# A change to a kernel

A Trainium2 kernel in Tile. Each change is traced through the code before it is run; then its result is given, and at the end why.

## The inputs

From the reference program:

~~~python
D_MODEL = 2048
BATCH = 1
SEQ = 256
DEPTH = 2
N_MIXERS = 2
N_HGRN_LAYERS = (DEPTH + N_MIXERS - 1) // N_MIXERS
N_NSA_LAYERS = DEPTH // N_MIXERS
RMS_EPS = 1e-6
HGRN_HEAD_DIM = 128
HGRN_HEADS = D_MODEL // HGRN_HEAD_DIM
HGRN_WIDTH = HGRN_HEADS * HGRN_HEAD_DIM
HGRN_CHUNK = 64
NSA_HEAD_DIM = 128
NSA_HEADS = D_MODEL // NSA_HEAD_DIM
NSA_KV_GROUPS = 4
NSA_HPG = NSA_HEADS // NSA_KV_GROUPS
NSA_WIDTH = NSA_HEADS * NSA_HEAD_DIM
NSA_KV_WIDTH = NSA_KV_GROUPS * NSA_HEAD_DIM
N_BRANCH = 3
CMP_BLOCK = 32
CMP_STRIDE = 16
SEL_BLOCK = 64
N_SELECT = 16
WINDOW = 512
PHI_HIDDEN = 128
Q_BLOCK = 32
NSA_PROJ_SIZES = (NSA_WIDTH,) + (NSA_KV_WIDTH,) * 6 + (NSA_HEADS * N_BRANCH, NSA_WIDTH)
NSA_PROJ = sum(NSA_PROJ_SIZES)
NUM_BUCKETS = 32
MAX_DISTANCE = 128
NEG_INF = -1e30
FORCE_SCORE = 1e9
kernel_name = "hybrid_hgrn2_nsa_interleaved"
_first_inputs = setup_inputs
_narrow_inputs = setup_inputs
~~~

The reference program's inputs, by name, type and shape:

~~~text
x: float32 [1, 256, 2048]
norm_gains: float32 [2, 2048]
final_gain: float32 [2048]
rel_bias: float32 [32, 16]
hgrn_lb: float32 [3, 2048]
hgrn_w_in: float32 [1, 2048, 8192]
hgrn_head_gain: float32 [1, 128]
hgrn_w_out: float32 [1, 2048, 2048]
nsa_w_in: float32 [1, 2048, 7216]
nsa_pe_k: float32 [1, 32, 128]
nsa_pe_v: float32 [1, 32, 128]
nsa_phi_k_w1: float32 [1, 4096, 128]
nsa_phi_k_b1: float32 [1, 128]
nsa_phi_k_w2: float32 [1, 128, 128]
nsa_phi_v_w1: float32 [1, 4096, 128]
nsa_phi_v_b1: float32 [1, 128]
nsa_phi_v_w2: float32 [1, 128, 128]
nsa_w_out: float32 [1, 2048, 2048]
~~~

## The kernel

This version passes the check below. Parts that the changes do not touch are left out, as marked.

~~~python
from contextlib import ExitStack
import concourse.bass as bass
import concourse.tile as tile
from concourse import mybir
from concourse._compat import with_exitstack
from concourse.masks import make_identity
F32 = mybir.dt.float32
F32R = mybir.dt.float32r
I32 = mybir.dt.int32
U32 = mybir.dt.uint32
AF = mybir.ActivationFunctionType
ALU = mybir.AluOpType
AX = mybir.AxisListType
P = 128
D = 2048
S = 256
KT = D // P
NH = 16
HD = 128
G = 4
EPS = 1e-6
NEG = -1e30
PIECE = 1024
RAW_BUFS = 6
SPLIT_BUFS = 4
LOAD_AHEAD = 8
SPLIT_AHEAD = 4
BIAS_BUFS = 2
SILU_SLOT = (2, 1, 2, 0)
CMP_BLOCK = 32
CMP_STRIDE = 16
NCMP = (S - CMP_BLOCK) // CMP_STRIDE + 1
QSCALE = HD ** -0.5
BUCKETS = 32
T5_LO = [0, 1, 2, 3, 4, 5, 6, 7, 8, 9, 10, 11, 12, 13, 14, 15]
T5_LO += [min(n for n in range(16, 129) if n ** 16 >= 16 ** 16 * 8 ** k) for k in range(16)]
C_Q, C_KC, C_VC, C_KS, C_VS, C_KW, C_VW, C_GATE, C_Z = 0, 2048, 2560, 3072, 3584, 4096, 4608, 5120, 5168
@with_exitstack
def kernel_body(ctx: ExitStack, tc: tile.TileContext, x, norm_gains, final_gain, rel_bias,
# ... lines 40 to 44 left out
    w_in1, w_out1, w_in2, w_out2 = hgrn_w_in[0], hgrn_w_out[0], nsa_w_in[0], nsa_w_out[0]
    const = ctx.enter_context(tc.tile_pool(name="const", bufs=1))
    dram = ctx.enter_context(tc.tile_pool(name="dram", bufs=1, space=bass.MemoryType.DRAM))
    raws = ctx.enter_context(tc.tile_pool(name="raws", bufs=RAW_BUFS))
    splits = ctx.enter_context(tc.tile_pool(name="splits", bufs=SPLIT_BUFS))
    psm = ctx.enter_context(tc.tile_pool(name="psm", bufs=4, space=bass.MemoryType.PSUM))
    psa = ctx.enter_context(tc.tile_pool(name="psa", bufs=4, space=bass.MemoryType.PSUM))
    ypool = ctx.enter_context(tc.tile_pool(name="ypool", bufs=1))
    ctx.enter_context(tc.manual_schedule())
    def main_bank():
        return psm.tile([P, 512], F32, tag="main", name="mainps")
    def aux_bank():
        return psa.tile([P, 512], F32, tag="aux", name="auxps")
    gn = const.tile([32, P], F32, name="gn")
    nc.scalar.dma_start(gn, norm_gains.rearrange("a (h d) -> (a h) d", d=P))
    ident = const.tile([P, P], F32, name="ident")
    make_identity(nc, ident)
    nc.scalar.activation(ident[:, 0:1], ident[:, 0:1], AF.Identity)
    mhalf = const.tile([P, 8], F32, name="mhalf")
    nc.gpsimd.memset(mhalf, -0.5)
    def rstd_of(dst, ssq, n):
        nc.gpsimd.tensor_scalar(dst, ssq, 1.0 / n, EPS, op0=ALU.mult, op1=ALU.add)
        nc.gpsimd.tensor_tensor(dst, dst, mhalf[:, :dst.shape[-1]], op=ALU.pow)
    def bcast_rows(dst, scaled, rstd):
        yield
        tp = aux_bank()
        for tt in range(2):
            nc.tensor.transpose(tp[:, tt * P:(tt + 1) * P], rstd[:, tt:tt + 1].to_broadcast([P, P]), ident)
        yield
        nc.vector.tensor_copy(dst, tp[:, :S])
        nc.vector.tensor_scalar(scaled, tp[:, :S], QSCALE, None, op0=ALU.mult)
    plan = []
    loaded, parts = {}, {}
    steps = []
    state = {"load": 0, "hi": 0, "lo": 0}
    def per_piece(ncols):
        return max(1, PIECE // ncols)
    def add_own(load, fn, done=None):
        plan.append((dict(load=load, fn=fn, done=done, before=None), None, bool(done)))
    def add_chunk(w, c0, ncols, kind, src, done=None, before=None, late=False, extra=None, cuts=None):
        n = max(1, PIECE // ncols)
        if cuts is None:
            cuts = [list(range(k, min(k + n, KT))) for k in range(0, KT, n)]
        ch = dict(w=w, c0=c0, n=ncols, kind=kind, src=src, done=done, before=before, late=late)
        for i, kts in enumerate(cuts):
            plan.append((ch, kts, i == len(cuts) - 1))
            for more in (extra or {}).get(i, ()):
                more()
    def emit_load(i):
        ch, kts, _ = plan[i]
        raw = raws.tile([P, PIECE], F32, tag="raw", name="raw")
        if ch is None or "load" in ch:
            (kts if ch is None else ch["load"])(raw)
            return raw
        n = ch["n"]
        nc.sync.dma_start(raw[:, :len(kts) * n].rearrange("p (k c) -> p k c", c=n),
                          ch["w"][kts[0] * P:(kts[-1] + 1) * P, ch["c0"]:ch["c0"] + n]
                          .rearrange("(k p) c -> p k c", p=P))
        return raw
    def emit_hi(i):
        ch, kts, _ = plan[i]
        raw = loaded.pop(i)
        if ch is None:
            return None
        m = PIECE if kts is None else len(kts) * ch["n"]
        hi = splits.tile([P, PIECE], F32R, tag="hi", name="hi")
        nc.scalar.copy(hi[:, :m], raw[:, :m])
        return raw, hi
    def emit_lo(i):
        ch, kts, _ = plan[i]
        if ch is None:
            return
        m = PIECE if kts is None else len(kts) * ch["n"]
        raw, hi = parts[i]
        lo = splits.tile([P, PIECE], F32R, tag="lo", name="lo")
        nc.vector.tensor_sub(lo[:, :m], raw[:, :m], hi[:, :m].bitcast(F32))
        if kts is None:
            parts[i] = hi, lo
            return
        parts[i] = [t[:, :m].rearrange("p (k c) -> p k c", c=ch["n"]) for t in (hi, lo)]
    def mm3(dst, ah, al, bh, bl, first, last):
        for n, (a, b) in enumerate(((ah, bh), (ah, bl), (al, bh))):
            nc.tensor.matmul(dst, a, b, start=first and n == 0, stop=last and n == 2, skip_group_check=True)
    def emit_products(i, between=None):
        ch, kts, last = plan[i]
        if kts is None:
            ch["fn"](*parts.pop(i))
            return
        n = ch["n"]
        ah, al = ch["src"]
        if kts[0] == 0:
            if ch["kind"] == "t":
                ch["ps"] = [main_bank() for _ in range(n // P)]
            elif 2 * n <= 512 and not ch["late"]:
                ps = main_bank()
                ch["ps"] = [ps[:, :n], ps[:, n:2 * n]]
            else:
                ch["ps"] = [main_bank()[:, :n] for _ in range(2)]
            ch["one"] = ch["kind"] == "n" and 2 * n <= 512 and not ch["late"]
            ch["held"] = []
        def feature_major(f, k, hv, lv):
            fs, ps = slice(f * P, (f + 1) * P), ch["ps"][f]
            nc.tensor.matmul(ps, hv[:, fs], xx[:, k].rearrange("p a t -> p (a t)"), start=k == 0, stop=False,
                             skip_group_check=True)
            nc.tensor.matmul(ps[:, S:], lv[:, fs], xh[:, k], start=False, stop=k == KT - 1, skip_group_check=True)
        def token_major(k, hv, lv, tts):
            for tt in tts:
                ts = slice(tt * P, (tt + 1) * P)
                mm3(ch["ps"][tt], ah[:, k, ts], al[:, k, ts], hv, lv, k == 0 and (tt == 0 or not ch["one"]),
                    k == KT - 1)
        hv, lv = parts.pop(i)
        if ch["late"] and kts[0] * n >= PIECE:
            ch["held"] += [(k, hv[:, j], lv[:, j]) for j, k in enumerate(kts)]
            if last:
                for tt in range(2):
                    for k, h, l in ch["held"]:
                        token_major(k, h, l, (tt,))
                    ch["late"](tt, ch["ps"][tt])
            return
        if ch["kind"] == "t":
            for f in range(n // P):
                for j, k in enumerate(kts):
                    feature_major(f, k, hv[:, j], lv[:, j])
                if f == 1 and between:
                    between()
            return
        for j, k in enumerate(kts):
            token_major(k, hv[:, j], lv[:, j], (0, 1))
    def run(gen, delay=0):
        def late():
            for _ in range(2 * delay):
                yield
            yield from gen
        steps.append(late())
    def advance():
        for g in list(steps):
            try:
                next(g)
            except StopIteration:
                steps.remove(g)
    def drain():
        while steps:
            advance()
    def beyond(i, ahead):
        while ahead > 0 and i < len(plan):
            ahead -= plan[i][0] is not None
            i += 1
        return i
    def prefetch(i, ahead):
        n = len(plan)
        while state["hi"] < beyond(i, ahead):
            parts[state["hi"]] = emit_hi(state["hi"])
            state["hi"] += 1
        while state["lo"] < beyond(i, ahead - 1):
            emit_lo(state["lo"])
            state["lo"] += 1
        while state["load"] < min(n, i + LOAD_AHEAD, state["lo"] + RAW_BUFS):
            loaded[state["load"]] = emit_load(state["load"])
            state["load"] += 1
    def start_piece(i):
        while state["hi"] <= min(i, len(plan) - 1):
            j = state["hi"]
            ch, kts, _ = plan[j]
            if ch and ch["before"]:
                ch["before"](kts)
            prefetch(j, 1)
            while state["lo"] <= j:
                emit_lo(state["lo"])
                state["lo"] += 1
            prefetch(j, 0)
    def flush():
        start_piece(2)
        finished = None
        for i, (ch, kts, last) in enumerate(plan):
            starting = ch is not None and ch["before"]
            if ch is not None:
# ... lines 221 to 223 left out
                advance()
            if not starting:
                prefetch(i, SPLIT_AHEAD)
            if ch is None:
                continue
            emit_products(i, (lambda: start_piece(i + 3)) if starting else None)
            if last and ch["done"]:
                finished = lambda ch=ch: ch["done"](ch.get("ps"))
            advance()
    x1_dram = dram.tile([S, D], F32, name="x1_dram")
    brev_dram = dram.tile([P, NH, 384], F32, name="brev_dram")
    ctxs = {n: ExitStack() for n in ("xg", "start")}
    xgp = ctxs["xg"].enter_context(tc.tile_pool(name="xgp", bufs=1))
    xx = xgp.tile([P, KT, 2, S], F32R, name="xx")
    xh, xl = xx[:, :, 0], xx[:, :, 1]
    yh = ypool.tile([P, KT, S], F32R, name="yh")
    yl = ypool.tile([P, KT, S], F32R, name="yl")
    rstd0 = const.tile([P, 2], F32, name="rstd0")
    rstd1 = const.tile([P, 2], F32, name="rstd1")
    rbc = const.tile([P, S], F32, name="rbc")
    rbcq = const.tile([P, S], F32, name="rbcq")
    pcol = const.tile([P, 2, P], F32, name="pcol")
    gcol = const.tile([P, 32], F32, name="gcol")
    lb = const.tile([P, NH], F32, name="lb")
    oml = const.tile([P, NH], F32, name="oml")
    masks = const.tile([P, 6, 32], U32, name="masks")
    rowmask = const.tile([P, 1], F32, name="rowmask")
# ... lines 251 to 253 left out
    hgain = pcol[:, 0, 48:49]
    def gather(ps, outs):
        outs = [o[:, a * S:(a + 1) * S] for o in outs for a in range(2)]
        for p, o in zip(ps, outs):
            nc.scalar.copy(o, p[:, S:])
        for p, o in zip(ps, outs):
            nc.vector.tensor_add(o, p[:, :S], o)
    flat = lambda ap: ap.rearrange("p a t -> p (a t)")
    sp = ctxs["start"].enter_context(tc.tile_pool(name="start", bufs=1))
    xt = sp.tile([P, 2, D], F32, name="xt")
    ssqp = sp.tile([P, 2, 4], F32, name="ssqp")
    ssq = sp.tile([P, 2], F32, name="ssq")
    junk = sp.tile([P, 512], F32, name="junk")
    def load_x(c):
        cs = slice(c * 256, (c + 1) * 256)
        nc.sync.dma_start(xt[:, :, cs], x_rows[:, cs].rearrange("(t p) c -> p t c", p=P))
    def split_x(kts):
        if kts[0] % 2:
            return
# ... lines 273 to 285 left out
    def norm_x():
        for _ in range(3):
            yield
        for c in range(4):
            for tt in range(2):
                nc.scalar.activation(junk, xt[:, tt, c * 512:(c + 1) * 512], AF.Square,
                                     accum_out=ssqp[:, tt, c:c + 1])
                yield
                yield
        nc.vector.reduce_sum(ssq, ssqp, axis=AX.X)
        rstd_of(rstd0, ssq, D)
    prow = sp.tile([P, 2, P], F32, name="prow")
    brev = const.tile([NH, 384], F32, name="brev")
    rb = sp.tile([BUCKETS, NH], F32, name="rb")
    def setup():
        si = sp.tile([P, 32], I32, name="si")
        ti = sp.tile([P, 32], I32, name="ti")
        nc.gpsimd.iota(si, pattern=[[0, 32]], base=0, channel_multiplier=1)
        nc.gpsimd.iota(ti, pattern=[[1, 32]], base=0, channel_multiplier=0)
        pidx = sp.tile([P, 1], F32, name="pidx")
        nc.gpsimd.iota(pidx, pattern=[[0, 1]], base=0, channel_multiplier=1, allow_small_or_imprecise_dtypes=True)
        thr = sp.tile([P, 7, 32], F32, name="thr")
        for l in range(7):
            nc.gpsimd.memset(thr[:, l], float(2 ** l // 2))
        bk = sp.tile([BUCKETS, 256], F32, name="bk")
        for b in range(BUCKETS):
            n0, n1 = T5_LO[b], (T5_LO[b + 1] if b + 1 < BUCKETS else 256)
            nc.gpsimd.memset(bk[:, 256 - n1:256 - n0], float(b))
        nc.gpsimd.memset(brev[:, 256:], NEG)
        for _ in range(6):
            yield
        nc.vector.tensor_scalar(si, si, 31, None, op0=ALU.bitwise_and)
        xi = sp.tile([P, 32], I32, name="xi")
        nc.vector.tensor_tensor(xi, si, ti, op=ALU.bitwise_xor)
        nc.vector.tensor_scalar(rowmask, pidx, float(CMP_BLOCK - 1), None, op0=ALU.is_ge)
        oneh = sp.tile([BUCKETS, 256], F32, name="oneh")
        nc.vector.tensor_scalar(oneh, bk, pidx[:BUCKETS], None, op0=ALU.is_equal)
        gt = sp.tile([P, 32], F32, name="gt")
        nc.vector.tensor_tensor(gt, ti, si, op=ALU.is_ge)
        xf = sp.tile([P, 32], F32, name="xf")
# ... lines 326 to 328 left out
        cg = sp.tile([P, 7, 32], F32, name="cg")
        nc.vector.tensor_tensor(cg, xf[:, None, :].to_broadcast([P, 7, 32]), thr, op=ALU.is_ge)
        nc.vector.tensor_mul(cg, cg, gt[:, None, :].to_broadcast([P, 7, 32]))
        mf = sp.tile([P, 6, 32], F32, name="mf")
# ... lines 333 to 336 left out
        yield
        pp = aux_bank()
        for i in range(2):
            nc.tensor.transpose(pp[:, i * P:(i + 1) * P], prow[:, i, :], ident)
        nc.tensor.matmul(pp[:NH, 256:512], rb, oneh, start=True, stop=True)
        yield
        nc.vector.tensor_copy(pcol.rearrange("p a b -> p (a b)"), pp[:, :2 * P])
        nc.vector.tensor_copy(brev[:, :256], pp[:NH, 256:512])
        yield
        lb3 = pcol[:, 0, 0:48].rearrange("p (a h) -> p a h", a=3)
        lbm = sp.tile([P, NH], F32, name="lbm")
        lbe = sp.tile([P, 3, NH], F32, name="lbe")
        nc.vector.tensor_max(lbm, lb3[:, 0], lb3[:, 1])
        nc.vector.tensor_max(lbm, lbm, lb3[:, 2])
        nc.vector.tensor_sub(lbe, lb3, lbm[:, None, :].to_broadcast([P, 3, NH]))
        yield
        nc.scalar.activation(lbe, lbe, AF.Exp)
        lbs = sp.tile([P, NH], F32, name="lbs")
# ... lines 355 to 358 left out
        nc.vector.tensor_mul(lb, lbe[:, 0], lbs)
        nc.vector.tensor_scalar(oml, lb, -1.0, 1.0, op0=ALU.mult, op1=ALU.add)
    def store_bias():
        for i in range(4):
            hs = slice(4 * i, 4 * i + 4)
            nc.gpsimd.dma_start(brev_dram[:, hs].rearrange("p h j -> h p j"),
                                brev[hs, None, :].to_broadcast([4, P, 384]))
            for _ in range(4):
                yield
    HG = {}
    def f_done(ps):
        for a in range(2):
            HG["F", a] = HG["pool"].tile([P, 512], F32, tag=f"Fg{a}", name="Fg")
            HG["K", a] = HG["pool"].tile([P, 512], F32, tag=f"Kg{a}", name="Kg")
        gather(ps, [HG["K", a] for a in range(2)])
    def f_of(s):
        for a in range(2):
            nc.vector.tensor_mul(pair(HG["K", a]), pair(HG["K", a]), rb2)
        yield
        yield
        for a in range(2):
            nc.scalar.activation(HG["F", a], HG["K", a], AF.Sigmoid)
            nc.scalar.activation(HG["K", a], HG["K", a], AF.Sigmoid, scale=-1.0)
            yield
            yield
        for a in range(2):
            Fg, Kg = HG["F", a], HG["K", a]
            for h in range(2):
                hs = slice(h * S, (h + 1) * S)
                c = 4 * s + 2 * a + h
                nc.vector.tensor_scalar(Fg[:, hs], Fg[:, hs], oml[:, c:c + 1], lb[:, c:c + 1],
                                        op0=ALU.mult, op1=ALU.add)
                nc.vector.tensor_scalar(Kg[:, hs], Kg[:, hs], oml[:, c:c + 1], None, op0=ALU.mult)
            yield
            yield
    def q_done(ps):
        for a in range(2):
            HG["Q", a] = HG["pool"].tile([P, 2, 512], F32, tag=f"QQ{a}", name="QQ")
        gather(ps, [HG["Q", a][:, 0] for a in range(2)])
        for a in range(2):
            nc.vector.tensor_mul(pair(HG["Q", a][:, 0]), pair(HG["Q", a][:, 0]), rbq2)
    def v_done(ps):
        vt = HG["pool"].tile([P, 2, 512], F32, tag="vt", name="vt")
        for tt in range(2):
            nc.scalar.activation(vt[:, tt], ps[tt], AF.Copy, scale=rstd0[:, tt:tt + 1])
        HG["v"] = vt
    def z_done(ps):
        sz = HG["pool"].tile([P, 2, 512], F32, tag="sz", name="sz")
        for tt in range(2):
            nc.scalar.activation(sz[:, tt], ps[tt], AF.Silu, scale=rstd0[:, tt:tt + 1])
        HG["z"] = sz
    def scores_of(a):
# ... lines 411 to 413 left out
        TT = HG["pool"].tile([P, 512], F32, tag=f"TT{a}", name="TT")
# ... lines 415 to 417 left out
        for l, h in enumerate((1, 2, 4, 8, 16, 32, 64, 128)):
# ... lines 419 to 445 left out
            if h < 128:
# ... lines 447 to 452 left out
                if h < 64:
# ... lines 454 to 456 left out
                    T = Tn
# ... lines 458 to 475 left out
    def mix_of(s, a):
        hg = HG["pool"]
        ST, vt, sz = HG["ST", a], HG["v"], HG["z"]
        yield
        o = aux_bank()
        ov = o.rearrange("p (t h d) -> p t h d", t=2, h=2)
        for hh in range(2):
            vs = [vt[:, tt, (2 * a + hh) * P:(2 * a + hh + 1) * P] for tt in range(2)]
            nc.tensor.matmul(ov[:, 0, hh], ST[:, hh, 0], vs[0], start=True, stop=True)
            nc.tensor.matmul(ov[:, 1, hh], ST[:, hh, 1], vs[0], start=True, stop=False)
            nc.tensor.matmul(ov[:, 1, hh], ST[:, hh, 2], vs[1], start=False, stop=True)
        yield
        oss = hg.tile([P, 4], F32, tag="oss", name="oss")
        rs = hg.tile([P, 4], F32, tag="rs", name="rs")
        y = hg.tile([P, 2, 2, P], F32, tag=f"y{a}", name="y")
        for tt in range(2):
            for hh in range(2):
                nc.scalar.activation(y[:, tt, hh], ov[:, tt, hh], AF.Square,
                                     accum_out=oss[:, 2 * tt + hh:2 * tt + hh + 1])
        rstd_of(rs, oss, HD)
        yield
        yield
        for tt in range(2):
            for hh in range(2):
                nc.vector.scalar_tensor_tensor(y[:, tt, hh], ov[:, tt, hh], rs[:, 2 * tt + hh:2 * tt + hh + 1],
                                               sz[:, tt, (2 * a + hh) * P:(2 * a + hh + 1) * P],
                                               op0=ALU.mult, op1=ALU.mult)
        yield
        yield
        yield
        yt = aux_bank()
        for hh in range(2):
            for tt in range(2):
                nc.tensor.transpose(yt[:, hh * S + tt * P:hh * S + (tt + 1) * P], y[:, tt, hh], ident)
        yield
        us = slice(4 * s + 2 * a, 4 * s + 2 * a + 2)
        dh, dl = (t[:, us].rearrange("p h t -> p (h t)") for t in (yh, yl))
        nc.scalar.activation(dh, yt, AF.Identity, scale=hgain)
        yield
        nc.vector.scalar_tensor_tensor(dl, yt, hgain, dh.bitcast(F32), op0=ALU.mult, op1=ALU.subtract)
    def open_hg():
        drain()
        ctxs.pop("start").close()
        ctxs["hg"] = ExitStack()
        HG["pool"] = ctxs["hg"].enter_context(tc.tile_pool(name="hg", bufs=1))
        for a in range(2):
            HG["ST", a] = HG["pool"].tile([P, 2, 3, P], F32, name=f"ST{a}")
            nc.gpsimd.memset(HG["ST", a], 0.0)
            HG["S32", a] = HG["pool"].tile([P, 4, 32], F32, name=f"S32{a}")
            nc.gpsimd.memset(HG["S32", a], 0.0)
    X = (xh, xl)
    for s in range(4):
        def on_f(ps, s=s):
            if s == 0:
                open_hg()
            if s == 0:
                run(bcast_rows(rbc, rbcq, rstd0))
                run(store_bias(), 8)
            f_done(ps)
            run(f_of(s), 1 if s == 0 else 0)
        def on_q(ps):
            q_done(ps)
            run(scores_of(0))
            run(scores_of(1))
        def on_z(ps, s=s):
            z_done(ps)
            run(mix_of(s, 0))
            run(mix_of(s, 1), 1)
        add_chunk(w_in1, 2048 + 512 * s, 512, "t", X, on_f, before=split_x if s == 0 else None,
                  cuts=[[0], [1]] + [[k, k + 1] for k in range(2, KT, 2)] if s == 0 else None)
        add_chunk(w_in1, 512 * s, 512, "t", X, on_q)
        add_chunk(w_in1, 4096 + 512 * s, 512, "n", X, v_done)
        add_chunk(w_in1, 6144 + 512 * s, 512, "n", X, on_z)
    ssq1 = const.tile([P, 2, 4], F32, name="ssq1")
    ssum = const.tile([P, 2], F32, name="ssum")
    tok = lambda ap, c0, n: ap[:, c0:c0 + n].rearrange("(t p) c -> p t c", p=P)
    res = {}
    def residual(name, ap, c0, n):
        return lambda: plan.append((None, residual_load(name, ap, c0, n), False))
    def residual_load(name, ap, c0, n):
        def load(raw):
            res[name] = raw[:, :2 * n].rearrange("p (t c) -> p t c", t=2)
            nc.sync.dma_start(res[name], tok(ap, c0, n))
        return load
    def x1_of(c, ps):
        x1p, xr = ctxs["x1p"], res["x", c]
        x1 = x1p.tile([P, 2, 512], F32, tag="x1", name="x1")
        sq = x1p.tile([P, 512], F32, tag="sq", name="sq")
        for tt in range(2):
# ... lines 565 to 576 left out
        ks = [4 * c + i for i in range(4)]
        srcs = [tps[i // 2][:, (i % 2) * S:(i % 2 + 1) * S] for i in range(4)]
        for k, src in zip(ks, srcs):
            nc.scalar.activation(xh[:, k, :], src, AF.Identity, scale=gcol[:, 16 + k:17 + k])
        yield
        for k, src in zip(ks, srcs):
# ... lines 583 to 585 left out
        for tt in range(2):
# ... lines 587 to 595 left out
    def on_x1(c):
        def done(ps):
            if c == 0:
                drain()
                ctxs.pop("hg").close()
                ctxs["x1c"] = ExitStack()
                ctxs["x1p"] = ctxs["x1c"].enter_context(tc.tile_pool(name="x1p", bufs=2))
            run(x1_of(c, ps))
        return done
# ... lines 605 to 607 left out
    NS = {}
    def open_ns():
        drain()
        ctxs.pop("x1p")
        ctxs.pop("x1c").close()
        ctxs["ns"] = ExitStack()
        NS["p2"] = ctxs["ns"].enter_context(tc.tile_pool(name="ns", bufs=2))
        n1 = ctxs["ns"].enter_context(tc.tile_pool(name="ns1", bufs=1))
        for name, shape in (("K", [P, G, 536]), ("Vs", [P, 2, 512]), ("Vw", [P, 2, 512])):
            NS[name] = [n1.tile(shape, F32R, name=name + part) for part in "hl"]
        NS["gate"] = n1.tile([P, 2, NH, 3], F32, name="gate")
        NS["one"] = n1.tile([P, 1], F32, name="one")
        nc.gpsimd.memset(NS["one"], 1.0)
        scratch = NS["p2"].tile([P, 816], F32, tag="L", name="scratch", bufs=1)
        NS["w2k"], NS["w2v"] = scratch[:, 0:P], scratch[:, P:2 * P]
        NS["abs"] = scratch[:66, 256:512]
        NS["hid"], NS["gelu"] = (scratch[:, c0:c0 + 64].rearrange("p (g n) -> p g n", g=G) for c0 in (512, 576))
        NS["bia"] = scratch[:, 640:641]
        nc.gpsimd.memset(NS["hid"][:, :, NCMP:], 0.0)
        for name, shape in (("Vc", [P, 512]), ("pc", [P, 2, 2, P])):
            NS[name] = n1.tile(shape, F32R, name=name)
            nc.gpsimd.memset(NS[name].bitcast(F32), 0.0)
        nc.gpsimd.dma_start(NS["w2k"], phi_k_w2[0])
        nc.gpsimd.dma_start(NS["w2v"], phi_v_w2[0])
    def kc_done(name, *args):
        def done(ps):
            if name == "kc":
                open_ns()
            kz = [NS["p2"].tile([P, 2, S], F32, tag="zs", name="kz") for _ in range(2)]
            gather(ps, [flat(k) for k in kz])
            for j in range(2):
                nc.vector.tensor_mul(kz[j], kz[j], rb2)
            run(compress(name, kz, *args))
        return done
    def compress(name, kz, pe0):
        ns = NS["p2"]
        kh = ns.tile([P, 66 * 16], F32R, tag="ot", name="kh")
        kl = ns.tile([P, 66 * 16], F32R, tag="ot", name="kl")
        pe = pcol[:, 1, pe0:pe0 + 32]
        srcs = [(slice(512 * j, 512 * j + 512), kz[j].rearrange("p a t -> p (a t)")) for j in range(2)]
        srcs.append((slice(1024, 1056), pe))
        yield
        for cs, src in srcs:
            nc.scalar.copy(kh[:, cs], src)
        yield
        yield
        for cs, src in srcs:
            nc.vector.tensor_sub(kl[:, cs], src, kh[:, cs].bitcast(F32))
        NS[name] = [t.rearrange("p (m q) -> p m q", q=16) for t in (kh, kl)]
    def compress_products(name, i):
        def products(wh, wl):
            if i == 0:
                NS[name, "ps"] = aux_bank()
            kh, kl = NS[name]
            wh, wl = (t.rearrange("p (a q c) -> p a q c", a=2, q=4) for t in (wh, wl))
            for q in range(4):
                mm3(NS[name, "ps"][:66, :256], kh[:, :, 4 * i + q], kl[:, :, 4 * i + q], wh[:, :, q, :], wl[:, :, q, :],
                    i == 0 and q == 0, i == 3 and q == 3)
        return products
# ... lines 667 to 691 left out
        yield
        cp = aux_bank()
        finish(cp, hid_all)
    def split_of(src, hi, lo, col=None):
        for s_, h in zip(src, hi):
            if col is None:
                nc.scalar.copy(h, s_)
            else:
                nc.scalar.activation(h, s_, AF.Copy, scale=col[0])
                col = col[1:] + col[:1]
        yield
        yield
        for s_, h, l in zip(src, hi, lo):
            if col is None:
                nc.vector.tensor_sub(l, s_, h.bitcast(F32))
            else:
                nc.vector.scalar_tensor_tensor(l, s_, col[0], h.bitcast(F32), op0=ALU.mult, op1=ALU.subtract)
                col = col[1:] + col[:1]
    def finish_k(cp, hid):
        n = NCMP + 1
        nc.tensor.matmul(cp[:, :G * n], NS["w2k"], hid.rearrange("p g n -> p (g n)"), start=True, stop=True)
        cp = cp[:, :G * n].rearrange("p (g n) -> p g n", g=G)
        run(split_of([cp, cp[:, :, 0:8]], *([t[:, :, 264:280], t[:, :, 0:8]] for t in NS["K"])))
    def finish_v(cp, hid):
        for g in range(G):
            nc.tensor.matmul(cp[:NCMP, g * P:(g + 1) * P], hid[:, g, :NCMP], NS["w2v"], start=True, stop=True)
        v, cp = NS["Vc"], cp[:NCMP]
        nc.scalar.copy(v[0:NCMP], cp)
        nc.scalar.copy(v[32:32 + NCMP], cp)
        nc.vector.tensor_sub(v[64:64 + NCMP], cp, v[0:NCMP].bitcast(F32))
    def k_done(off):
        def done(ps):
            ks = [NS["p2"].tile([P, 2, S], F32, tag="zs", name="ks") for _ in range(2)]
            gather(ps, [flat(k) for k in ks])
            for j in range(2):
                nc.vector.tensor_mul(ks[j], ks[j], rb2)
            run(split_of(ks, *([t[:, 2 * j:2 * j + 2, off:off + 256] for j in range(2)] for t in NS["K"])))
        return done
    def vs_done(ps):
        run(split_of(ps, *([t[:, tt] for tt in range(2)] for t in NS["Vs"]),
                     [rstd1[:, tt:tt + 1] for tt in range(2)]))
    def vw_done(j):
        n = 280 if j == 0 else 232
        def done(ps):
            gate = NS["gate"]
            run(split_of([p[:, :n] for p in ps], *([t[:, tt, 280 * j:280 * j + n] for tt in range(2)] for t in NS["Vw"]),
                         [rstd1[:, tt:tt + 1] for tt in range(2)]))
            if j == 1:
                for tt in range(2):
                    nc.scalar.activation(gate[:, tt].rearrange("p h c -> p (h c)"), ps[tt][:, 232:280], AF.Sigmoid,
                                         scale=rstd1[:, tt:tt + 1])
                NS["bias"] = {}
                for a in range(2):
                    get_bias(0, a)
                nc.vector.tensor_scalar(gate[:, 0, :, 0], gate[:, 0, :, 0], rowmask, None, op0=ALU.mult)
        return done
    def q_done1(g):
        def done(ps):
            qs = [NS["p2"].tile([P, 2, S], F32, tag="zs", name="qs") for _ in range(2)]
            gather(ps, [flat(q) for q in qs])
            for a in range(2):
                nc.vector.tensor_mul(qs[a], qs[a], rbq2)
                run(q_split(g, a, qs[a]), 1 + 2 * a)
            if g == 0:
                for n in range(G):
                    run(attend(n), 12 * n + 2)
        return done
    def q_split(g, a, q):
        NS["q", g, a] = [NS["p2"].tile([P, 2, S], F32R, tag="q" + part, name="q" + part, bufs=3) for part in "hl"]
        yield from split_of([q], *([t] for t in NS["q", g, a]))
    def get_bias(g, a):
        b = NS["p2"].tile([P, 2, S], F32, tag="bias", name="bias", bufs=BIAS_BUFS)
        src = brev_dram[:, 4 * g + 2 * a:4 * g + 2 * a + 2, :]
        nc.gpsimd.dma_start(b, bass.AP(tensor=src.tensor, offset=src.offset + HD - 1,
                                       ap=[[NH * 384 - 1, P], [384, 2], [1, S]]))
        NS["bias"][a] = b
    def attend(g):
        ns, gate = NS["p2"], NS["gate"]
        gs = slice(g * P, (g + 1) * P)
        bias = NS["bias"]
        pT, L = {}, {}
        def logits(h):
# ... lines 774 to 780 left out
            l = ns.tile([P, 816], F32, tag="L", name="L", bufs=1)
            mx = ns.tile([P, 6], F32, tag="mx", name="mx")
            sm = ns.tile([P, 6], F32, tag="sm", name="sm")
            bi = bias[h // 2][:, h % 2]
            nc.gpsimd.memset(l[:, 263:288], 0.0)
            prt = ((1, b0[:, 8:136], bi[:, 128:256], l[:, 0:128]),
                   (0, b0[:, 0:7], bi[:, 159:256:16], l[:, 256:263]),
                   (2, b0[:, 136:264], bi[:, 128:256], l[:, 128:256]),
                   (4, b1[:, 0:256], bi, l[:, 304:560]),
                   (3, b1[:, 256:271], bi[:, 31:256:16], l[:, 288:303]),
                   (5, b2[:, 0:256], bi, l[:, 560:816]))
            L[h] = l, sm, prt, mx
        def biased(h):
            l, sm, prt, mx = L[h]
            for i, lg, b, dst in prt:
                nc.vector.tensor_tensor_reduce(out=dst, in0=lg, in1=b, op0=ALU.add, op1=ALU.max, scale=1.0,
                                               scalar=-3e38, accum_out=mx[:, i:i + 1])
            nc.vector.tensor_scalar(mx, mx, -1.0, None, op0=ALU.mult)
        def exps(h):
            l, sm, prt, mx = L[h]
            for i, lg, b, dst in prt:
                nc.scalar.activation(dst, dst, AF.Exp, bias=mx[:, i:i + 1], accum_out=sm[:, i:i + 1])
        def weigh(h):
            l, sm, prt, _ = L[h]
            sm3 = sm.rearrange("p (t c) -> p t c", t=2)
            nc.vector.reciprocal(sm, sm)
            nc.vector.tensor_mul(sm3, sm3, gate[:, :, 4 * g + h, :])
            for i, lg, b, dst in prt:
                if i in (4, 5):
                    nc.scalar.activation(dst, dst, AF.Copy, scale=sm[:, i:i + 1])
                else:
                    nc.vector.tensor_scalar(dst, dst, sm[:, i:i + 1], None, op0=ALU.mult)
        def transposes(h):
            l, _, _, _ = L.pop(h)
            a, hh = h // 2, h % 2
            if hh == 0:
                pT[a] = [ns.tile([P, 6, 2, P], F32R, tag="p" + part, name="p" + part, bufs=1) for part in "hl"]
            t1, t2 = aux_bank(), aux_bank()
            for i, c0 in enumerate((0, 128, 304, 432)):
                nc.tensor.transpose(t1[:, i * P:(i + 1) * P], l[:, c0:c0 + P], ident)
            for i, c0 in enumerate((560, 688)):
                nc.tensor.transpose(t2[:, i * P:(i + 1) * P], l[:, c0:c0 + P], ident)
            nc.tensor.transpose(t2[:47, 256:384], l[:, 256:303], ident)
            L["t", h] = t1, t2
# ... lines 825 to 841 left out
        def values(a, half):
            if half == 0:
                pT["o"] = aux_bank()
                if a == 0:
                    ot = ns.tile([P, 66 * 16], F32, tag="ot", name="ot")
# ... lines 847 to 856 left out
        def values_out(a):
            o = pT["o"]
            nc.scalar.copy(pT["ot"][:, 2 * a:2 * a + 2], o.rearrange("p (t h c) -> p h t c", t=2, h=2))
        turns = {}
        def at(slot, after, f, *a):
            turns.setdefault(2 * slot + after, []).append((f, a))
# ... lines 863 to 876 left out
        for n in range(max(turns) + 1):
            for f, a in turns.get(n, ()):
                f(*a)
            yield
    def z_done1(g):
        def done(ps):
            zs = [NS["p2"].tile([P, 2, S], F32, tag="zs", name="zs") for _ in range(2)]
            gather(ps, [flat(z) for z in zs])
            run(gated(g, zs, NS.pop(("o", g))))
        return done
    def gated(g, zs, ov):
        ks = [slice(4 * g + 2 * a, 4 * g + 2 * a + 2) for a in range(2)]
        for a in range(2):
            nc.vector.tensor_mul(zs[a], zs[a], rb2)
        for _ in range(2 * SILU_SLOT[g] + 1):
            yield
        for a in range(2):
            nc.scalar.activation(zs[a], zs[a], AF.Silu)
        if g + 1 < G:
            nc.scalar.activation(NS["one"], NS["one"], AF.Exp, scale=0.0)
        steps_between = (3, 2, 5) if g + 1 < G else (1, 2, 2)
        for _ in range(steps_between[0]):
            yield
        for a in range(2):
            nc.vector.tensor_mul(zs[a], zs[a], ov[:, a])
        for _ in range(steps_between[1]):
            yield
        for a in range(2):
            nc.scalar.copy(yh[:, ks[a]], zs[a])
        for _ in range(steps_between[2]):
            yield
        for a in range(2):
            nc.vector.tensor_sub(yl[:, ks[a]], zs[a], yh[:, ks[a]].bitcast(F32))
    def w1_piece(name, w1, i, b1, finish):
        wv = w1[0].rearrange("(a q d) c -> d a q c", a=2, d=P)
        def load(raw):
            rv = raw.rearrange("p (a q c) -> p a q c", a=2, q=4)
            for a in range(2):
                nc.sync.dma_start(rv[:, a], wv[:, a, 4 * i:4 * i + 4])
        def done(_):
            run(phi(name, b1, finish))
        return lambda: add_own(load, compress_products(name, i), done if i == 3 else None)
    kw1 = lambda i: w1_piece("kc", phi_k_w1, i, pcol[:, 0, 49:50], finish_k)
    vw1 = lambda i: w1_piece("vc", phi_v_w1, i, pcol[:, 0, 50:51], finish_v)
    add_chunk(w_in2, C_KC, 512, "t", X, kc_done("kc", 0),
              extra={1: [residual(("x", 3), x_rows, 1536, 512)]})
    add_chunk(w_in2, C_VC, 512, "t", X, kc_done("vc", 32),
              extra={3 + i: [kw1(i)] for i in range(4)})
    add_chunk(w_in2, C_KS, 512, "t", X, k_done(8), extra={3 + i: [vw1(i)] for i in range(4)})
    add_chunk(w_in2, C_KW, 512, "t", X, k_done(280))
    add_chunk(w_in2, C_VS, 512, "n", X, vs_done)
    for j in range(2):
        add_chunk(w_in2, C_VW + 280 * j, 280, "n", X, vw_done(j))
    for kind, g in (("q", 0), ("q", 1), ("q", 2), ("z", 0), ("q", 3), ("z", 1), ("z", 2), ("z", 3)):
        if kind == "q":
            add_chunk(w_in2, C_Q + 512 * g, 512, "t", X, q_done1(g))
        else:
            add_chunk(w_in2, C_Z + 512 * g, 512, "t", X, z_done1(g))
    FN = {}
    def open_fin():
        drain()
        ctxs.pop("ns").close()
        ctxs.pop("xg").close()
        ctxs["fin"] = ExitStack()
        fin = ctxs["fin"].enter_context(tc.tile_pool(name="fin", bufs=1))
        for name, shape in (("x2", [P, 2, D]), ("fg", [P, D]), ("ssq", [P, 2, 4]), ("ss", [P, 2]), ("ms", [P, 2, 3]),
                            ("sq", [P, 512])):
            FN[name] = fin.tile(shape, F32, name="fin_" + name)
        nc.gpsimd.dma_start(FN["fg"], bass.AP(tensor=final_gain.tensor, offset=final_gain.offset,
                                              ap=[[0, P], [1, D]]))
    def x2_of(c, c0, n, ps):
        x2 = FN["x2"][:, :, c0:c0 + n]
        for tt in range(2):
            nc.vector.tensor_add(x2[:, tt], ps[tt], res["x1", c][:, tt])
        yield
        for tt in range(2):
            nc.scalar.activation(FN["sq"][:, :n], x2[:, tt], AF.Square, accum_out=FN["ssq"][:, tt, c:c + 1])
        yield
        for tt in range(2):
            nc.vector.tensor_mul(x2[:, tt], x2[:, tt], FN["fg"][:, c0:c0 + n])
        if c == 3:
            mean_so_far()
    def x2_done(c, c0, n):
        def done(ps):
            if c == 0:
                open_fin()
            run(x2_of(c, c0, n, ps))
        return done
    def finish(tt, ps):
        ms, x2, fg = FN["ms"][:, tt], FN["x2"][:, tt], FN["fg"]
        nc.vector.tensor_add(x2[:, 1792:], ps, res["x1", 4][:, tt])
        nc.vector.tensor_tensor_reduce(out=FN["sq"][:, :256], in0=x2[:, 1792:], in1=x2[:, 1792:], op0=ALU.mult,
                                       op1=ALU.add, scale=1.0 / D, scalar=ms[:, 0:1], accum_out=ms[:, 1:2])
        nc.gpsimd.tensor_tensor(ms[:, 2:3], ms[:, 1:2], mhalf[:, :1], op=ALU.pow)
        rows, rs = out_rows[tt * P:(tt + 1) * P], ms[:, 2:3]
        nc.scalar.activation(x2[:, 0:512], x2[:, 0:512], AF.Copy, scale=rs)
        nc.vector.tensor_scalar(x2[:, 512:1024], x2[:, 512:1024], rs, None, op0=ALU.mult)
        nc.scalar.dma_start(rows[:, 0:512], x2[:, 0:512])
        nc.sync.dma_start(rows[:, 512:1024], x2[:, 512:1024])
        nc.vector.tensor_scalar(x2[:, 1024:1792], x2[:, 1024:1792], rs, None, op0=ALU.mult)
        nc.vector.scalar_tensor_tensor(x2[:, 1792:], x2[:, 1792:], rs, fg[:, 1792:], op0=ALU.mult, op1=ALU.mult)
        nc.sync.dma_start(rows[:, 1024:], x2[:, 1024:])
    def mean_so_far():
        for tt in range(2):
            nc.vector.reduce_sum(FN["ss"][:, tt:tt + 1], FN["ssq"][:, tt], axis=AX.X)
            nc.vector.tensor_scalar(FN["ms"][:, tt, 0:1], FN["ss"][:, tt:tt + 1], 1.0 / D, EPS, op0=ALU.mult, op1=ALU.add)
    cols = [(0, 512), (512, 512), (1024, 512), (1536, 256), (1792, 256)]
    for c, (c0, n) in enumerate(cols):
        last = c == len(cols) - 1
# ... lines 986 to 1013 left out
_INS = ['x', 'norm_gains', 'final_gain', 'rel_bias', 'hgrn_lb', 'hgrn_w_in', 'hgrn_head_gain', 'hgrn_w_out',
        'nsa_w_in', 'nsa_pe_k', 'nsa_pe_v', 'nsa_phi_k_w1', 'nsa_phi_k_b1', 'nsa_phi_k_w2',
        'nsa_phi_v_w1', 'nsa_phi_v_b1', 'nsa_phi_v_w2', 'nsa_w_out']
_OUTS = [((1, 256, 2048), 'float32')]
def kernel(**inputs):
# ... lines 1019 to 1025 left out
    for name in _INS:
        a = _np.ascontiguousarray(inputs[name])
        arrays[f"in_{name}_dram"] = a
        args.append(nc.dram_tensor(f"in_{name}_dram", a.shape, _mybir.dt.from_np(a.dtype), kind="ExternalInput").ap())
    for i, (shape, dtype) in enumerate(_OUTS):
        dt = _mybir.dt.from_np(_np.dtype(dtype))
        args.append(nc.dram_tensor(f"out_{i}_dram", shape, dt, kind="ExternalOutput").ap())
# ... lines 1033 to 1038 left out
~~~

## The check

Each version is built for the chip and then run in the instruction-level simulator with its race detector on. The run must end, and the outputs must be finite and agree with the reference within bounds. A version can fail by a data race, a semaphore race, a deadlock, NaN or inf, wrong values, a read of memory that it has not written, or a refusal by the build. The simulator fills memory that was never written with NaN and refuses most reads of bytes that still belong to an earlier tile. Tile gives a tile its slot at its first write; tiles of one tag take their slots in the order in which the code first writes them, while other ready work may be reordered; a deadlock over slots is found when the kernel is built.

## Change 1, to the kernel above

~~~diff
--- before.py
+++ after.py
@@ -81,11 +81,11 @@
         return max(1, PIECE // ncols)
     def add_own(load, fn, done=None):
         plan.append((dict(load=load, fn=fn, done=done, before=None), None, bool(done)))
-    def add_chunk(w, c0, ncols, kind, src, done=None, before=None, late=False, extra=None, cuts=None):
+    def add_chunk(w, c0, ncols, kind, src, done=None, before=None, late=False, extra=None, cuts=None, take=None):
         n = max(1, PIECE // ncols)
         if cuts is None:
             cuts = [list(range(k, min(k + n, KT))) for k in range(0, KT, n)]
-        ch = dict(w=w, c0=c0, n=ncols, kind=kind, src=src, done=done, before=before, late=late)
+        ch = dict(w=w, c0=c0, n=ncols, kind=kind, src=src, done=done, before=before, late=late, take=take)
         for i, kts in enumerate(cuts):
             plan.append((ch, kts, i == len(cuts) - 1))
             for more in (extra or {}).get(i, ()):
@@ -227,11 +227,13 @@
             if ch is None:
                 continue
             emit_products(i, (lambda: start_piece(i + 3)) if starting else None)
+            if last and ch.get("take"):
+                ch["take"](ch["ps"])
             if last and ch["done"]:
                 finished = lambda ch=ch: ch["done"](ch.get("ps"))
             advance()
     x1_dram = dram.tile([S, D], F32, name="x1_dram")
-    brev_dram = dram.tile([P, NH, 384], F32, name="brev_dram")
+    bias_dram = dram.tile([NH, 384], F32, name="bias_dram")
     ctxs = {n: ExitStack() for n in ("xg", "start")}
     xgp = ctxs["xg"].enter_context(tc.tile_pool(name="xgp", bufs=1))
     xx = xgp.tile([P, KT, 2, S], F32R, name="xx")
@@ -295,7 +297,7 @@
         nc.vector.reduce_sum(ssq, ssqp, axis=AX.X)
         rstd_of(rstd0, ssq, D)
     prow = sp.tile([P, 2, P], F32, name="prow")
-    brev = const.tile([NH, 384], F32, name="brev")
+    brow = const.tile([NH, 384], F32, name="brow")
     rb = sp.tile([BUCKETS, NH], F32, name="rb")
     def setup():
         si = sp.tile([P, 32], I32, name="si")
@@ -310,8 +312,8 @@
         bk = sp.tile([BUCKETS, 256], F32, name="bk")
         for b in range(BUCKETS):
             n0, n1 = T5_LO[b], (T5_LO[b + 1] if b + 1 < BUCKETS else 256)
-            nc.gpsimd.memset(bk[:, 256 - n1:256 - n0], float(b))
-        nc.gpsimd.memset(brev[:, 256:], NEG)
+            nc.gpsimd.memset(bk[:, n0:n1], float(b))
+        nc.gpsimd.memset(brow, NEG)
         for _ in range(6):
             yield
         nc.vector.tensor_scalar(si, si, 31, None, op0=ALU.bitwise_and)
@@ -341,7 +343,7 @@
         nc.tensor.matmul(pp[:NH, 256:512], rb, oneh, start=True, stop=True)
         yield
         nc.vector.tensor_copy(pcol.rearrange("p a b -> p (a b)"), pp[:, :2 * P])
-        nc.vector.tensor_copy(brev[:, :256], pp[:NH, 256:512])
+        nc.vector.tensor_copy(brow[:, HD - 1:HD - 1 + 256], pp[:NH, 256:512])
         yield
         lb3 = pcol[:, 0, 0:48].rearrange("p (a h) -> p a h", a=3)
         lbm = sp.tile([P, NH], F32, name="lbm")
@@ -359,14 +361,12 @@
         nc.vector.tensor_mul(lb, lbe[:, 0], lbs)
         nc.vector.tensor_scalar(oml, lb, -1.0, 1.0, op0=ALU.mult, op1=ALU.add)
     def store_bias():
-        for i in range(4):
-            hs = slice(4 * i, 4 * i + 4)
-            nc.gpsimd.dma_start(brev_dram[:, hs].rearrange("p h j -> h p j"),
-                                brev[hs, None, :].to_broadcast([4, P, 384]))
-            for _ in range(4):
-                yield
+        nc.gpsimd.dma_start(bias_dram, brow)
+        yield
     HG = {}
-    def f_done(ps):
+    def f_take(ps):
+        if "pool" not in HG:
+            open_hg()
         for a in range(2):
             HG["F", a] = HG["pool"].tile([P, 512], F32, tag=f"Fg{a}", name="Fg")
             HG["K", a] = HG["pool"].tile([P, 512], F32, tag=f"Kg{a}", name="Kg")
@@ -391,10 +391,11 @@
                 nc.vector.tensor_scalar(Kg[:, hs], Kg[:, hs], oml[:, c:c + 1], None, op0=ALU.mult)
             yield
             yield
-    def q_done(ps):
+    def q_take(ps):
         for a in range(2):
             HG["Q", a] = HG["pool"].tile([P, 2, 512], F32, tag=f"QQ{a}", name="QQ")
         gather(ps, [HG["Q", a][:, 0] for a in range(2)])
+    def q_done():
         for a in range(2):
             nc.vector.tensor_mul(pair(HG["Q", a][:, 0]), pair(HG["Q", a][:, 0]), rbq2)
     def v_done(ps):
@@ -527,23 +528,20 @@
     for s in range(4):
         def on_f(ps, s=s):
             if s == 0:
-                open_hg()
-            if s == 0:
                 run(bcast_rows(rbc, rbcq, rstd0))
                 run(store_bias(), 8)
-            f_done(ps)
             run(f_of(s), 1 if s == 0 else 0)
         def on_q(ps):
-            q_done(ps)
+            q_done()
             run(scores_of(0))
             run(scores_of(1))
         def on_z(ps, s=s):
             z_done(ps)
             run(mix_of(s, 0))
             run(mix_of(s, 1), 1)
-        add_chunk(w_in1, 2048 + 512 * s, 512, "t", X, on_f, before=split_x if s == 0 else None,
+        add_chunk(w_in1, 2048 + 512 * s, 512, "t", X, on_f, take=f_take, before=split_x if s == 0 else None,
                   cuts=[[0], [1]] + [[k, k + 1] for k in range(2, KT, 2)] if s == 0 else None)
-        add_chunk(w_in1, 512 * s, 512, "t", X, on_q)
+        add_chunk(w_in1, 512 * s, 512, "t", X, on_q, take=q_take)
         add_chunk(w_in1, 4096 + 512 * s, 512, "n", X, v_done)
         add_chunk(w_in1, 6144 + 512 * s, 512, "n", X, on_z)
     ssq1 = const.tile([P, 2, 4], F32, name="ssq1")
@@ -629,12 +627,14 @@
             nc.gpsimd.memset(NS[name].bitcast(F32), 0.0)
         nc.gpsimd.dma_start(NS["w2k"], phi_k_w2[0])
         nc.gpsimd.dma_start(NS["w2v"], phi_v_w2[0])
+    def zs_take(ps):
+        if "p2" not in NS:
+            open_ns()
+        NS["zs"] = [NS["p2"].tile([P, 2, S], F32, tag="zs", name="zs") for _ in range(2)]
+        gather(ps, [flat(z) for z in NS["zs"]])
     def kc_done(name, *args):
         def done(ps):
-            if name == "kc":
-                open_ns()
-            kz = [NS["p2"].tile([P, 2, S], F32, tag="zs", name="kz") for _ in range(2)]
-            gather(ps, [flat(k) for k in kz])
+            kz = NS["zs"]
             for j in range(2):
                 nc.vector.tensor_mul(kz[j], kz[j], rb2)
             run(compress(name, kz, *args))
@@ -692,15 +692,15 @@
         yield
         cp = aux_bank()
         finish(cp, hid_all)
-    def split_of(src, hi, lo, col=None):
+    def split_of(src, hi, lo, col=None, apart=2):
         for s_, h in zip(src, hi):
             if col is None:
                 nc.scalar.copy(h, s_)
             else:
                 nc.scalar.activation(h, s_, AF.Copy, scale=col[0])
                 col = col[1:] + col[:1]
-        yield
-        yield
+        for _ in range(apart):
+            yield
         for s_, h, l in zip(src, hi, lo):
             if col is None:
                 nc.vector.tensor_sub(l, s_, h.bitcast(F32))
@@ -721,8 +721,7 @@
         nc.vector.tensor_sub(v[64:64 + NCMP], cp, v[0:NCMP].bitcast(F32))
     def k_done(off):
         def done(ps):
-            ks = [NS["p2"].tile([P, 2, S], F32, tag="zs", name="ks") for _ in range(2)]
-            gather(ps, [flat(k) for k in ks])
+            ks = NS["zs"]
             for j in range(2):
                 nc.vector.tensor_mul(ks[j], ks[j], rb2)
             run(split_of(ks, *([t[:, 2 * j:2 * j + 2, off:off + 256] for j in range(2)] for t in NS["K"])))
@@ -735,7 +734,7 @@
         def done(ps):
             gate = NS["gate"]
             run(split_of([p[:, :n] for p in ps], *([t[:, tt, 280 * j:280 * j + n] for tt in range(2)] for t in NS["Vw"]),
-                         [rstd1[:, tt:tt + 1] for tt in range(2)]))
+                         [rstd1[:, tt:tt + 1] for tt in range(2)], apart=0))
             if j == 1:
                 for tt in range(2):
                     nc.scalar.activation(gate[:, tt].rearrange("p h c -> p (h c)"), ps[tt][:, 232:280], AF.Sigmoid,
@@ -747,8 +746,7 @@
         return done
     def q_done1(g):
         def done(ps):
-            qs = [NS["p2"].tile([P, 2, S], F32, tag="zs", name="qs") for _ in range(2)]
-            gather(ps, [flat(q) for q in qs])
+            qs = NS["zs"]
             for a in range(2):
                 nc.vector.tensor_mul(qs[a], qs[a], rbq2)
                 run(q_split(g, a, qs[a]), 1 + 2 * a)
@@ -761,9 +759,8 @@
         yield from split_of([q], *([t] for t in NS["q", g, a]))
     def get_bias(g, a):
         b = NS["p2"].tile([P, 2, S], F32, tag="bias", name="bias", bufs=BIAS_BUFS)
-        src = brev_dram[:, 4 * g + 2 * a:4 * g + 2 * a + 2, :]
-        nc.gpsimd.dma_start(b, bass.AP(tensor=src.tensor, offset=src.offset + HD - 1,
-                                       ap=[[NH * 384 - 1, P], [384, 2], [1, S]]))
+        src = bias_dram[4 * g + 2 * a:4 * g + 2 * a + 2, :]
+        nc.gpsimd.dma_start(b, bass.AP(tensor=src.tensor, offset=src.offset, ap=[[1, P], [384, 2], [1, S]]))
         NS["bias"][a] = b
     def attend(g):
         ns, gate = NS["p2"], NS["gate"]
@@ -782,6 +779,7 @@
             mx = ns.tile([P, 6], F32, tag="mx", name="mx")
             sm = ns.tile([P, 6], F32, tag="sm", name="sm")
             bi = bias[h // 2][:, h % 2]
+            bi = bass.AP(tensor=bi.tensor, offset=bi.offset + S - 1, ap=[list(bi.ap[0]), [-1, S]])
             nc.gpsimd.memset(l[:, 263:288], 0.0)
             prt = ((1, b0[:, 8:136], bi[:, 128:256], l[:, 0:128]),
                    (0, b0[:, 0:7], bi[:, 159:256:16], l[:, 256:263]),
@@ -880,9 +878,7 @@
             yield
     def z_done1(g):
         def done(ps):
-            zs = [NS["p2"].tile([P, 2, S], F32, tag="zs", name="zs") for _ in range(2)]
-            gather(ps, [flat(z) for z in zs])
-            run(gated(g, zs, NS.pop(("o", g))))
+            run(gated(g, NS["zs"], NS.pop(("o", g))))
         return done
     def gated(g, zs, ov):
         ks = [slice(4 * g + 2 * a, 4 * g + 2 * a + 2) for a in range(2)]
@@ -918,20 +914,20 @@
         return lambda: add_own(load, compress_products(name, i), done if i == 3 else None)
     kw1 = lambda i: w1_piece("kc", phi_k_w1, i, pcol[:, 0, 49:50], finish_k)
     vw1 = lambda i: w1_piece("vc", phi_v_w1, i, pcol[:, 0, 50:51], finish_v)
-    add_chunk(w_in2, C_KC, 512, "t", X, kc_done("kc", 0),
+    add_chunk(w_in2, C_KC, 512, "t", X, kc_done("kc", 0), take=zs_take,
               extra={1: [residual(("x", 3), x_rows, 1536, 512)]})
-    add_chunk(w_in2, C_VC, 512, "t", X, kc_done("vc", 32),
+    add_chunk(w_in2, C_VC, 512, "t", X, kc_done("vc", 32), take=zs_take,
               extra={3 + i: [kw1(i)] for i in range(4)})
-    add_chunk(w_in2, C_KS, 512, "t", X, k_done(8), extra={3 + i: [vw1(i)] for i in range(4)})
-    add_chunk(w_in2, C_KW, 512, "t", X, k_done(280))
+    add_chunk(w_in2, C_KS, 512, "t", X, k_done(8), take=zs_take, extra={3 + i: [vw1(i)] for i in range(4)})
+    add_chunk(w_in2, C_KW, 512, "t", X, k_done(280), take=zs_take)
     add_chunk(w_in2, C_VS, 512, "n", X, vs_done)
     for j in range(2):
         add_chunk(w_in2, C_VW + 280 * j, 280, "n", X, vw_done(j))
     for kind, g in (("q", 0), ("q", 1), ("q", 2), ("z", 0), ("q", 3), ("z", 1), ("z", 2), ("z", 3)):
         if kind == "q":
-            add_chunk(w_in2, C_Q + 512 * g, 512, "t", X, q_done1(g))
+            add_chunk(w_in2, C_Q + 512 * g, 512, "t", X, q_done1(g), take=zs_take)
         else:
-            add_chunk(w_in2, C_Z + 512 * g, 512, "t", X, z_done1(g))
+            add_chunk(w_in2, C_Z + 512 * g, 512, "t", X, z_done1(g), take=zs_take)
     FN = {}
     def open_fin():
         drain()
~~~

### Trace

1. The diff in order:
- `add_chunk` gains `take`, stored in `ch`. `flush` calls `ch["take"](ch["ps"])` right after the last `emit_products`, before `finished` is set and before the closing `advance()`.
- `brev_dram` [128,16,384] becomes `bias_dram` [16,384]; `brev` becomes `brow`. The `bk` columns and the NEG fill change, and the copy goes to columns 127:383. `store_bias` is one DMA.
- `f_done` becomes `f_take` (tags `Fg*`, `Kg*`, and `open_hg`). `q_done` splits into `q_take` (`QQ*`) and the multiply.
- `zs_take` allocates the two `zs` tiles, gathers four main banks, and calls `open_ns` the first time. The kc, k, q and z done functions read `NS["zs"]`.
- `split_of` gains `apart`, 0 for vw. `get_bias` reads with partition step 1; `logits` reverses `bi`. Chunks receive takes.

2. Bias values. The old row held bias(255-j) at column j, and `b[p,s]` read column 127+s-p, which is bias(128+p-s). The new row holds bias(n) at column 127+n. The DMA gives b[p,c] = row[p+c], and the reversed view reads c = 255-s, so n = p+255-s-127 = 128+p-s. At p=0, s=128 both give n=0. At p=0, s=255 the new column is 0, which is NEG, and the old column was 382, also NEG. At p=127, s=0 the new column is 382, n=255, inside 384. The values are identical.

3. Who writes those columns? `nc.gpsimd.memset(brow, NEG)` writes all 384, then `tensor_copy(brow[:, HD - 1:HD - 1 + 256], ...)` writes 127..382 later in program order; the overlap is a tracked write after write. `bk[:, n0:n1]` runs from 0 to 256 without gaps because the last bucket ends at 256. `store_bias` starts after the drain in `open_hg`, so `setup` has been emitted. Column 383 is NEG and `get_bias` never reads it.

4. Are the operands legal? The DRAM source repeats bytes across partitions, which the Trainium skill's DMA page allows for a source. The SBUF view keeps `bi.ap[0]` as its partition dimension and steps -1 only inside the row. Its sub-slices have lengths 128, 7, 256 and 15, equal to their partners. Offset h%2*256+255 stays inside the tile. How the builder tracks a negative step is not shown, so nothing rests on it.

5. `open_hg` from `f_take`: does closing `start` cut off `split_x`? `start_piece` has already called `before` for every piece of the first chunk, and `drain()` empties `norm_x` and `setup`. `f_of(0)` still begins two yields late, behind `bcast_rows`. That place is sound.

6. Cadence, needed for every early allocation. Each real piece calls `advance()` near its start and again at its end. Lines 221 to 223, where the pending `finished` is evidently called, are left out; the printed `advance()` follows them. A chunk of 512 columns has 16/2 = 8 pieces, hence 16 advances. A generator started by a done at piece 0 of the following chunk gets advances 1 and 2 in piece 0, and 15 and 16 in piece 7. The new take in piece 7 falls between 15 and 16. The old gather fell in the piece after, behind 16. If the done ran after the first advance, the generator would be later still.

7. `zs` holds two slots, and each take needs both. Does every reader of the old pair come before the take? `compress` reads last on advance 4, since it has one yield and then two more before `nc.vector.tensor_sub(kl...)`. `split_of` in `k_done` reads last on advance 3. `q_split` for a=1 has six delay yields and two apart, so it reads last on advance 9. All precede advance 15.

8. `gated` is the long reader. Its yields are `2 * SILU_SLOT[g] + 1`, then `steps_between`. For g=0: 5 + 3 + 2 + 5 = 15 yields, so the final `nc.vector.tensor_sub(yl[:, ks[a]], zs[a], ...)` runs on advance 16. For g=1: 3 + 10 = 13 yields, advance 14. For g=2: 15 yields, advance 16. For g=3: 1 + 1 + 2 + 2 = 6 yields.

9. The plan order is q0 q1 q2 z0 q3 z1 z2 z3. Generator z0 starts at piece 0 of q3. At piece 7 of q3, `zs_take` runs after advance 15 and before advance 16. It creates two new `zs` tiles and emits `nc.scalar.copy(o, p[:, S:])`, their first write, then `nc.vector.tensor_add(o, p[:, :S], o)`. Only afterwards does advance 16 emit the two `tensor_sub` instructions that read the old pair. No plan entry between z0 and q3 adds an advance, since these chunks have no `extra`.

10. Could the slots be free anyway? A tile's release depends on all its accessors, so the old pair is released only after those subtracts. The ScalarE copy needs a slot and waits for a VectorE subtract. The VectorE add waits for the ScalarE copy. The subtract stands behind the add in the VectorE stream: `ctx.enter_context(tc.manual_schedule())` indicates the emitted order is kept, and the skill's PSUM page calls the VectorE queue strict FIFO. The chain closes: copy, subtract, add, copy. Before the change the subtract was emitted first and the chain was open.

11. Does stale data result instead? No: the release covers the late reader, so the slot is withheld and not overwritten. z2 followed by the take of z3 repeats the same pattern.

12. The remaining places. `f_take` and `q_take` reuse one-buffer tags one advance earlier; the yields of `scores_of` are partly left out, but it has about three chunks to finish. `apart=0` only moves the subtract right after its copy, and the dependency through `h` is tracked. `open_ns` inside the first take drains `x1_of` and precedes every use of `NS["p2"]`. Main banks are evacuated earlier than before, which relaxes them.

13. Forecast: the bias rewrite holds value for value. The fault met first is the slot cycle on `zs` at the end of the q3 chunk, fixed by the counts of 15 yields against 15 advances. It should be reported as a deadlock when the kernel is built. The remaining doubt is in the left-out lines of `flush` and in whether the manual schedule could let the subtract go ahead.

Verdict before the run: it deadlocks (chance of passing: 17 in 100).

### Result

The version deadlocked.

~~~text
DeadlockException: Deadlock detected!
Tile zs_8189 (needed by I-8191, InstTensorCopy from kernel.py::260) is waiting for a slot of tag 'zs' (without tag= or offset=, a tile's tag is its name) of pool 'ns' (bufs=2); all of that tag's slots are held by zs_7815, zs_7816.
Tile mainps_8227 (needed by I-8231, InstMatmult from kernel.py::147) is waiting for a slot of tag 'main' of pool 'psm' (bufs=4); all of that tag's slots are held by mainps_7860, mainps_7861, mainps_7862, mainps_7863.
Tile L_8412 (needed by I-8415, InstMemset from kernel.py::783) is waiting for a slot of tag 'L' (without tag= or offset=, a tile's tag is its name) of pool 'ns' (bufs=1); all of that tag's slots are held by L_8259.
Tile raw_8286 (needed by I-8287, InstDMACopy from kernel.py::100) is waiting for a slot of tag 'raw' (without tag= or offset=, a tile's tag is its name) of pool 'raws' (bufs=6); all of that tag's slots are held by raw_7994, raw_8046, raw_8090, raw_8135, raw_8171, raw_8225.
If the tiles on a line above must be live at the same time, raise bufs= for their tag or give some of them another tag.
  line 1029, in kernel: with _tile.TileContext(nc) as tc:
~~~

## Trying a fix

Steps 8 to 10 found this. zs_8189, wanted by the line 260 scalar copy in gather, is the new pair; zs_7815 and zs_7816 are likely z0's, still owed the subtract of advance 16. The main, L and raw lines likely follow. The same slip sits at g=2.

~~~diff
--- before.py
+++ after.py
@@ -891,5 +891,5 @@
         if g + 1 < G:
             nc.scalar.activation(NS["one"], NS["one"], AF.Exp, scale=0.0)
-        steps_between = (3, 2, 5) if g + 1 < G else (1, 2, 2)
+        steps_between = (3, 2, 3) if g + 1 < G else (1, 2, 2)
         for _ in range(steps_between[0]):
             yield
~~~

For g=0 and g=2 the yields become 5 + 3 + 2 + 3 = 13, so the subtracts come on advance 14, before the take after advance 15; g=1 ends on advance 12. One advance stays spare for the left-out lines of flush. No space is added, and the copy into yh still comes first. The reversed bias view and a second fault hidden behind the deadlock remain the risks, judged modest. Chance of passing: 84 in 100.

The patched version passed the check.

The run bears out the count: with the last `zs` readers emitted before the take, the slot cycle is gone and no second fault shows, though the patched version was not run on a chip. The patch cures the fault and keeps all of change 1. It gives up two advances of distance between the copy into `yh` and the subtract, for g=1 as well, where the old count already cleared the take. The spare advance allows for left-out lines of `flush`.

## Why change 1 failed

A slot passes on only after its last reader. A reader that stands in its engine's queue behind an instruction that waits for the new tile cannot free the slot for it. Here the subtracts stand behind the VectorE adds of `gather`, and those adds wait for the ScalarE copies that need the slots. The message names the tag, the waiting copy and the holders; the rest of the chain is read from the code. In the passing kernel, `gather` ran inside the done function of the following piece, after advance 16, so even the longest `gated` path had emitted its subtracts before the new pair was written.

On a chip. The build stops while the instructions are being ordered, so no program exists and nothing reaches a chip.

The trace in hindsight. Steps 8 to 10 decided it, and their counts hold. Steps 6 and 12 rested partly on left-out lines of `flush` and `scores_of`. The result settles the doubt of step 13: the schedule did not move the subtract ahead. The patched version keeps the bias rewrite with its reversed view, the other takes and `apart=0`, so none of them fails the check.

To carry over. When a tile's allocation and first write move earlier in a manually ordered kernel, count the yields of every generator that still reads the tag's old tiles and compare them with the advances emitted before the new point. Where no other slot of the tag is free, a reader that comes later is safe only if nothing ahead of it, on its own engine or among what it waits for, waits for the new tile. The longest `gated` path missed here by a single advance.
